# A change to a kernel

A Trainium2 kernel in raw Bass. Each change is traced through the code before it is run; then its result is given, and at the end why.

## The inputs

From the reference program:

~~~python
D_MODEL = 1024
BATCH = 1
SEQ = 512
DEPTH = 2
N_MIXERS = 2
N_GDN_LAYERS = (DEPTH + N_MIXERS - 1) // N_MIXERS
N_MLA_LAYERS = DEPTH // N_MIXERS
GDN_HEADS = 8
GDN_HEAD_DIM = 128
GDN_KEY_DIM = GDN_HEADS * GDN_HEAD_DIM
GDN_VALUE_DIM = GDN_HEADS * GDN_HEAD_DIM
GDN_CONV = 4
GDN_CHUNK = 64
GDN_IN = 2 * GDN_KEY_DIM + 2 * GDN_VALUE_DIM + 2 * GDN_HEADS
MLA_HEADS = 8
MLA_NOPE = 128
MLA_ROPE = 64
MLA_V = 128
MLA_Q_RANK = 384
MLA_KV_RANK = 256
MLA_IN = MLA_Q_RANK + MLA_KV_RANK + MLA_ROPE
ROPE_THETA = 10000.0
Q_BLOCK = 128
D_FF = ((8 * D_MODEL + 3 * 256 - 1) // (3 * 256)) * 256
N_MOD = 6
EPS = 1e-6
DEPTH_2 = 1
RET_HEADS = 4
RET_QK_DIM = 128
RET_V_DIM = 256
RET_CHUNK = 128
ATTN_Q_HEADS = 16
ATTN_KV_HEADS = 2
ATTN_HEAD_DIM = 64
WINDOW = 128
ATTN_BLOCK = 128
D_FF_2 = -(-8 * D_MODEL // (3 * 256)) * 256
RET_QK = RET_HEADS * RET_QK_DIM
RET_V = RET_HEADS * RET_V_DIM
ATTN_Q = ATTN_Q_HEADS * ATTN_HEAD_DIM
ATTN_KV = ATTN_KV_HEADS * ATTN_HEAD_DIM
def setup_inputs(seed=0):
    out = dict(first_inputs(seed))
    for name, value in second_inputs(seed + 1).items():
        if name != "x":
            out[name + "_2"] = value
    return out
def setup_inputs(seed=0):
    import zlib
    import numpy as np
    out = dict(_drawn_inputs(seed))
    spreads = {}
    factors = {'gdn_norm_g': 3.941,
     'mla_q_norm_g': 8.0,
     'mla_kv_norm_g': 7.739,
     'ln1_g_2': 3.765,
     'b_in_2': 2.796,
     'ret_norm_g_2': 8.0,
     'attn_sinks_2': 64.0,
     'ln2_g_2': 12.15,
     'lnf_g_2': 7.718}
    for name, (base, spread) in spreads.items():
        noise = np.random.default_rng([zlib.crc32(name.encode()), seed]).standard_normal(out[name].shape)
        drawn = base * np.exp(spread * noise) if base else spread * noise
        out[name] = __import__('jax').numpy.asarray(drawn.astype(out[name].dtype))
    for name, factor in factors.items():
        out[name] = (out[name] * factor).astype(out[name].dtype)
    return out
~~~

## The kernel

This version passes the check below. Parts that the changes do not touch are left out, as marked.

~~~python
import numpy as np
import concourse.bass as bass
from concourse import mybir
from contextlib import ExitStack
P = 128
DM, T, NT = 1024, 512, 4
KC = DM // P
SLAB = 2048
EPS = 1e-6
DFF = 2816
FA, FB = 16, 6
GH = 8
N_AB, N_GDN, N_OUT = 1, 16, 4
N_GUA, N_DNA, N_GUB, N_DNB = FA, KC, FB, KC // 2
N_FFN = N_GUA + N_DNA + N_GUB + N_DNB
N_MIN, N_MLA = 3, 16
N_RET, N_GR, N_KV, N_AQ, N_GA = 12, 8, 2, 4, 8
G_AB = 0
G_GDN = G_AB + N_AB
G_GOUT = G_GDN + N_GDN
G_FFN0 = G_GOUT + N_OUT
G_MIN = G_FFN0 + N_FFN
G_MLA = G_MIN + N_MIN
G_MOUT = G_MLA + N_MLA
G_FFN1 = G_MOUT + N_OUT
G_RET = G_FFN1 + N_FFN
G_GR = G_RET + N_RET
G_KV = G_GR + N_GR
G_AQ = G_KV + N_KV
G_GA = G_AQ + N_AQ
G_ROUT = G_GA + N_GA
G_FFN2 = G_ROUT + N_OUT
N_SLABS = G_FFN2 + N_FFN
ADA_L = 24
ADA_SKEW = 4
ADA0 = 8 - ADA_SKEW
ADA_P = 6
V = {}
def _vec(name, n, at=[0]):
    V[name] = at[0]
    at[0] += n
# ... lines 42 to 45 left out
NV = sum((8, 96, 16, 16, 96, 1, 1, 1, 3, 2, 8, 8, 42, 8, 8, 8, 16, 1, 4, 2, 1, 4))
C_ID, C_ONE, C_NEG, C_CAUS = 0, 128, 256, 384
NC_ = 512
class Chain:
    def __init__(self, eng, sem):
        self.eng, self.sem, self.base, self.at, self.i, self.per = eng, sem, 0, 0, None, 0
    def enter(self, i, per):
        self.i, self.per, self.at = i, per, 0
    def leave(self, n):
        assert self.at == self.per, (self.at, self.per)
        self.base, self.at, self.i = self.base + n * self.per, 0, None
    def link(self, ins):
        ins.then_inc(self.sem, 1)
        if self.i is None:
            self.base += 1
            self.eng.wait_ge(self.sem, self.base)
        else:
            self.at += 1
            self.eng.wait_ge(self.sem, self.i * self.per + (self.base + self.at))
class Slab:
    def __init__(self, b, i=None, step=0):
        self.b, self.i, self.step, self.slot = b, i, step, b % 2
    def plus(self, k):
        return self.b + k if self.i is None else self.i * self.step + (self.b + k)
    def prior(self, k=0, times=1):
        n = ((self.b - self.slot) // 2 + k) * times
        return n if self.i is None else self.i * (self.step // 2 * times) + n
    def next(self, k=1):
        return Slab(self.b + k, self.i, self.step)
def at(base, i=None, step=0):
    return base if i is None else i * step + base
def loop(eng, n, body, chain=None, per=0):
    with eng.Fori(0, n) as i:
        if chain:
            chain.enter(i, per)
        body(i)
    if chain:
        chain.leave(n)
def build(nc, slabs, ada, vecs, consts, masks, rope, vbias, pos, xin, out):
    fp32, f32r, i32 = mybir.dt.float32, mybir.dt.float32r, mybir.dt.int32
    ALU, ACT, AX = mybir.AluOpType, mybir.ActivationFunctionType, mybir.AxisListType
    V_, S_, T_ = nc.vector, nc.scalar, nc.tensor
    ctx = ExitStack()
    with ctx:
        def sb(name, shape, dt=fp32, scope=ctx):
            return scope.enter_context(nc.sbuf_tensor(name, shape, dt))
        def sem(name):
            return ctx.enter_context(nc.semaphore(name))
# ... lines 94 to 108 left out
        D = [ctx.enter_context(nc.psum_tensor(f"D{i}", [P, 2, T], fp32)) for i in range(4)]
# ... lines 110 to 137 left out
        bcast = nc.dram_tensor("bcast", (3 * GH, T), fp32, kind="Internal").ap()
# ... lines 139 to 166 left out
        TAB = 7 * T
# ... lines 168 to 226 left out
        def h_batch(pe, hb):
            return lambda k: pe.wait_ge(h_ready, KC * hb + k + 1)
# ... lines 229 to 242 left out
        def split_hi(act, s, n=SLAB):
            act.wait_ge(slab_in[s.slot], s.prior(1, 16))
            if s.b >= 2:
                act.wait_ge(slab_done, s.plus(-1))
            S_.activation(hi[s.slot][:, 0:n], raw[s.slot][:, 0:n], ACT.Copy).then_inc(hi_ready, 1)
        def split_lo(dve, s, n=SLAB):
            dve.wait_ge(hi_ready, s.plus(1))
            V_.tensor_tensor(lo[s.slot][:, 0:n], raw[s.slot][:, 0:n], hi[s.slot][:, 0:n],
                             ALU.subtract).then_inc(lo_ready, 1)
        def ada_chunks(pool, chain, a):
            r3 = adar[a.slot].rearrange("p (k n) -> p k n", k=KC)
            pool.wait_ge(ada_in[a.slot], a.prior(1, 16))
            chain.link(nc.gpsimd.tensor_tensor(r3, r3, cact[:].unsqueeze(2).to_broadcast([P, KC, 2 * P]), ALU.mult))
            for n in (4, 2, 1):
                last = nc.gpsimd.tensor_tensor(r3[:, 0:n], r3[:, 0:n], r3[:, n:2 * n], ALU.add)
                if n > 1:
                    chain.link(last)
            last.then_inc(ada_sum, 1)
        def ada_pool(pool, chain):
            def body(i):
                for j in range(2):
                    ada_chunks(pool, chain, Slab(ADA0 + j, i, 2))
            loop(pool, (2 * ADA_L - 8) // 2, body, chain, 6)
        ADA_FIRST = ((0, 4), (1, 5), (2, 6), (3, 7))
# ... lines 267 to 269 left out
        def row_summed(eng, g, h):
            eng.wait_ge(go_done if g % 2 else ada_done, g // 2 * 2 + h + 1)
# ... lines 272 to 287 left out
        def first_cols_pe(pe, g, h):
            pe.wait_ge(row_ready, 2 * g + h + 1)
            for m in range(2):
                last = T_.matmul(first_bank[g][:, 2 * h + m:2 * h + m + 1], st[:, 2 * h + m, :], ones[:, 0:1],
                                 start=True, stop=True)
            last.then_inc(first_col, 1)
        def first_act(act, g):
            for h in range(2):
                row_summed(act, g, h)
                S_.activation(st[:, 2 * h:2 * h + 2, :].rearrange("p a n -> p (a n)"), row_bank[h],
                              ACT.Copy).then_inc(row_ready, 1)
        def load_first(sp, g):
            for h in range(2):
                src = ada[ADA_FIRST[g][h], :, :]
                if g % 2:
                    if g > 1:
                        sp.wait_ge(go_done, h + 1)
                    sp.dma_start(go[:, 4 * h:4 * h + 4, :].rearrange("p c t -> p (c t)"), src).then_inc(go_in[h], 16)
                else:
                    if g > 1:
                        sp.wait_ge(ada_done, h + 1)
                    sp.dma_start(adar[h][:], src).then_inc(ada_in[h], 16)
# ... lines 310 to 331 left out
        def ada_pe(pe, a, wait_mod=0):
            if wait_mod:
                pe.wait_ge(mod_ready, wait_mod)
            pe.wait_ge(ada_sum, a.plus(1 - ADA0))
            for m in range(2):
                last = T_.matmul(D[3][:, 1, bass.ds(at(2 * (a.b + ADA_SKEW) + m, a.i, 2 * a.step), 1)],
                                 adar[a.slot][:, m * P:(m + 1) * P], ones[:, 0:1], start=True, stop=True)
            last.then_inc(ada_done, 1)
        def load_slab(sp, s, src=None):
            if s.b >= 2:
                sp.wait_ge(lo_ready, s.plus(-1))
            sp.dma_start(raw[s.slot][:], slabs[bass.ds(s.plus(0), 1), :, :].rearrange("a p n -> p (a n)")
                         if s.i is not None else slabs[s.b if src is None else src, :, :]).then_inc(slab_in[s.slot], 16)
        def load_ada(sp, a):
            if a.b >= 2:
                sp.wait_ge(ada_done, a.plus(-1))
            sp.dma_start(adar[a.slot][:], ada[bass.ds(a.plus(ADA_SKEW), 1), :, :].rearrange("a p n -> p (a n)")
                         ).then_inc(ada_in[a.slot], 16)
        PLAIN, FINAL = (0, 5), (1, 2, 3, 4, 6, 7)
        def norm_pe(pe, n, nsq, chunks=range(KC)):
            for c in chunks:
                pe.wait_ge(sq_ready, KC * PLAIN.index(n) + c + 1)
                last = T_.matmul(D[2][:, 0, :], ones, nsq[:, c % 2, :], start=(c == 0), stop=(c == KC - 1))
                last.then_inc(sq_used, 1)
        def x_normed(n):
            return lambda eng: eng.wait_ge(xg_ready, KC * n)
        def x_written(eng, g):
            for s in (Slab(g - 1), Slab(g - 2)):
                eng.wait_ge(bank_free[s.slot], s.prior(1))
        def square(act, n, nsq, c):
            if c >= 2 or n:
                act.wait_ge(sq_used, KC * PLAIN.index(n) + c - 1)
            S_.activation(nsq[:, c % 2, :], x[:, c, :], ACT.Square, scale=DM ** -0.5).then_inc(sq_ready, 1)
# ... lines 365 to 393 left out
        def norm_x_dve(dve, n, nrs, gain):
            dve.wait_ge(rms_ready, 2 * n + 2)
            for c in range(KC):
                V_.scalar_tensor_tensor(out=x[:, c, :], in0=x[:, c, :], scalar=gain(c), in1=nrs,
                                        op0=ALU.mult, op1=ALU.mult).then_inc(xg_ready, 1)
        def to_h_act(act, src):
            for c in range(KC):
                S_.activation(hH[:, c, :], src[:, c, :], ACT.Copy).then_inc(hh_ready, 1)
        def to_h_dve(dve, hb, src):
            for c in range(KC):
                dve.wait_ge(hh_ready, KC * hb + c + 1)
                V_.tensor_tensor(hL[:, c, :], src[:, c, :], hH[:, c, :], ALU.subtract).then_inc(h_ready, 1)
        def add_chunk(s, m, c, gate):
            xc = x[:, bass.ds(c, 1), :].rearrange("p a n -> p (a n)")
            return V_.scalar_tensor_tensor(out=xc, in0=D[s.slot][:, m, :], scalar=gate(c) if gate else 1.0, in1=xc,
                                           op0=ALU.mult, op1=ALU.add)
        def add_act(act, base, n):
            def body(i):
                for j in range(2):
                    split_hi(act, Slab(base + j + 2, i, 2))
            loop(act, n // 2, body)
        def add_dve(dve, base, n, nt, gate):
            def body(i):
                for j in range(2):
                    s = Slab(base + j, i, 2)
                    dve.wait_ge(slab_done, s.plus(1))
                    for m in range(nt):
                        last = add_chunk(s, m, at(nt * j + m, i, 2 * nt), gate)
                    last.then_inc(bank_free[s.slot], 1)
                    split_lo(dve, s.next(2))
            loop(dve, n // 2, body)
# ... lines 425 to 437 left out
        def final_act(act, base, f):
            for j in range(N_OUT):
                s = Slab(base + j)
                if j + 2 <= N_OUT:
                    split_hi(act, s.next(2))
                to = sg if j else af
                if j >= 2:
                    act.wait_ge(fold_ready, 3 * f + j - 1)
                act.wait_ge(x_added, N_OUT * f + j + 1)
                S_.activation(to[:, 0, :], x[:, 2 * j, :], ACT.Square, scale=DM ** -0.5).then_inc(fsq_ready, 1)
                act.wait_ge(bank_free[s.slot], s.prior(1))
                S_.activation(to[:, 1, :], x[:, 2 * j + 1, :], ACT.Square, scale=DM ** -0.5).then_inc(fsq_ready, 1)
# ... lines 450 to 463 left out
        MD = lambda layer, part: 48 * layer + KC * part
        def gain_cols(chain, norm, src, layer, part):
            chain.link(V_.scalar_tensor_tensor(
                out=gsc[:, KC * norm:KC * norm + KC], in0=mod[:, MD(layer, part):MD(layer, part) + KC], scalar=1.0,
                in1=vec[:, V[src] + KC * layer:V[src] + KC * layer + KC], op0=ALU.add, op1=ALU.mult))
        def mod_dve(dve, chain, lo_, hi_, ada_n):
            dve.wait_ge(ada_done, ada_n)
            V_.tensor_tensor(mod[:, lo_:hi_], D[3][:, 1, lo_:hi_], vec[:, V["ada_b"] + lo_:V["ada_b"] + hi_],
                             ALU.add).then_inc(mod_ready, 1)
        PAIR = 4
# ... lines 474 to 481 left out
        def over(ap, n=NT):
            return ap.unsqueeze(1).to_broadcast([P, n, P])
        W = D[3][:, 0, :]
        Q_SEQ = lambda x: 1 if x == 0 else 3 * x + 1
        K_SEQ = lambda x: 2 if x == 0 else 3 * x + 2
        V_SEQ = lambda x: 3 * x + 3
        GATE_SEQ = lambda x: 13 + x
        SEQ = {}
# ... lines 490 to 492 left out
        def unit_done(eng, s, m):
            if m == 0:
                eng.wait_ge(gg["half_done"], s)
            else:
                eng.wait_ge(slab_done, s + 1)
        def unit_free(eng, s, m):
            if m == 0:
                eng.wait_ge(gg["half_free"], s)
            else:
                eng.wait_ge(bank_free[s % 2], Slab(s).prior(1))
        def freed(s, m):
            return gg["half_free"] if m == 0 else bank_free[s % 2]
        unit_bank = lambda s, m: D[0 if s == K_SEQ(0) else 1][:, m, :]
        def rows_dve_1(dve, chain):
            L = chain.link
            a_, u_ = rtmp[:, 0, :], rtmp[:, 1, :]
            beta = rows[:, 1, :]
            dve.wait_ge(slab_done, 1)
            L(V_.tensor_scalar(a_, D[0][0:GH, 0, :], vec[0:GH, V["dt_b"]:V["dt_b"] + 1], None, ALU.add))
            L(V_.tensor_copy(beta, D[0][0:GH, 1, :]))
            V_.scalar_tensor_tensor(out=u_, in0=a_, scalar=-1.0, in1=a_, op0=ALU.mult, op1=ALU.max).then_inc(bank_free[0], 1)
        def rows_dve_2(dve, chain):
            L = chain.link
            u_, w_ = rtmp[:, 1, :], rtmp[:, 2, :]
            gc, dl = rows[:, 0, :], rows[:, 2, :]
            dve.wait_ge(gg["row"], 2)
            L(V_.tensor_scalar(w_, u_, 1.0, None, ALU.add))
            L(V_.tensor_copy(gc, w_))
            L(V_.tensor_scalar(dl, w_, 1.0, None, ALU.subtract))
            V_.tensor_scalar(w_, dl, 0.0, None, ALU.is_equal).then_inc(gg["rowd"], 1)
        def rows_dve_3(dve, chain):
            L = chain.link
# ... lines 525 to 542 left out
        def rows_dve_4(dve):
            beta, nbe, w_ = rows[:, 1, :], rows[:, 3, :], rtmp[:, 2, :]
            dve.wait_ge(gg["row"], 5)
            V_.scalar_tensor_tensor(out=nbe, in0=beta, scalar=-1.0, in1=w_, op0=ALU.mult,
                                    op1=ALU.mult).then_inc(gg["rowd"], 1)
        def tsc_dve(dve):
            dve.wait_ge(gg["rowp"], 1)
            V_.tensor_copy(tsc[:].rearrange("p a t h -> p (a t h)"), W[:, 0:4 * NT * GH]).then_inc(gg["tsc"], 1)
            dve.wait_ge(gg["tsc"], 1)
        def rows_pe(pe):
            pe.wait_ge(gg["rowd"], 3)
            for a in range(4):
                for t in range(NT):
                    o = (a * NT + t) * GH
                    last = T_.transpose(W[:, o:o + GH], rows[:, a, t * P:t * P + P], ident[0:GH, 0:GH])
            last.then_inc(gg["rowp"], 1)
        def rows_out(sp):
            sp.wait_ge(gg["row"], 5)
            sp.dma_start(bcast[0:GH, :], rows[:, 0, :]).then_inc(gg["row_out"], 16)
            sp.dma_start(bcast[GH:2 * GH, :], rows[:, 1, :]).then_inc(gg["row_out"], 16)
            sp.dma_start(bcast[2 * GH:3 * GH, :], rtmp[:, 2, :]).then_inc(gg["row_out"], 16)
            sp.wait_ge(gg["row_out"], 48)
        def row_in(sp, dst, kind, x, done):
            for m in range(2):
                h = kind * GH + 2 * x + m
                sp.dma_start(dst[:, m, :], bcast[h:h + 1, :].to_broadcast([P, T])).then_inc(gg[done], 16)
        def gdn_act(act):
            w = lambda n, k: act.wait_ge(gg[n], k)
            def silu(t_, s, m):
                unit_free(act, s, m)
                S_.activation(t_[:, m, :], t_[:, m, :], ACT.Silu).then_inc(gg["act"], 1)
            def acted(n):
                w("act", n)
            def square_unit(t_, f_, m, n):
                acted(n)
                S_.activation(f_[:, m, :], t_[:, m, :], ACT.Square).then_inc(gg["fsq"], 1)
            def log_unit(f_, m, n):
                w("ssq", n)
                S_.activation(f_[:, m, :], W, ACT.Ln, bias=eps).then_inc(gg["fln"], 1)
            def exp_pair(f_, n):
                w("fln", n)
                S_.activation(f_[:], f_[:], ACT.Exp, scale=-0.5).then_inc(gg["fex"], 1)
            def decay(x):
                w("dtd", x + 1)
                S_.activation(dt[:], dt[:], ACT.Exp).then_inc(gg["dte"], 1)
# ... lines 588 to 628 left out
                def gate(g, m):
                    s = GATE_SEQ(g)
                    unit_done(act, s, m)
                    if g:
                        w("gog", 2 * (g - 1) + m + 1)
                    else:
                        w("qdd", 3)
                    S_.activation(gs[:, m, :], unit_bank(s, m), ACT.Silu).then_inc(freed(s, m), 1)
                def pb_copy(lv, m):
                    w("pp", 12 * p + 2 * (lv - 1) + m + 1)
                    S_.activation(pb[:, m, :], D[0][:, m, :], ACT.Copy).then_inc(gg["pb"], 1)
                def zz_copy(lv, m):
                    w("xt", 14 * p + 2 * lv + m + 1)
                    S_.activation(zi[:, m, :], D[2][:, m, :], ACT.Copy).then_inc(gg["zz"], 1)
                def level(lv):
                    for m in range(2):
                        pb_copy(lv, m)
                        if lv > 1:
                            zz_copy(lv - 1, m)
                def vn_copy(t):
                    w("vp", NT * p + t + 1)
                    S_.activation(vn[:], D[0][:, :, 0:P], ACT.Copy).then_inc(gg["vn"], 1)
                def to_h(c):
                    act.wait_ge(slab_done, GATE_SEQ(3) + 1)
                    w("gog", c + 1)
                    if c >= 6:
                        w("gof", c - 2)
                    S_.activation(hH[:, c, :], go[:, c, :], ACT.Copy).then_inc(hh_ready, 1)
# ... lines 657 to 742 left out
        def gdn_dve(dve, chain):
            L = chain.link
# ... lines 745 to 758 left out
            def gaps(x):
                w("gc_in", 32 * (x + 1))
                for m in range(2):
                    gcj = tsc[:, 0, :, 2 * x + m:2 * x + m + 1].to_broadcast([P, NT, P])
                    last = V_.tensor_tensor(half_t(dt, m), half_t(dt, m), gcj, ALU.subtract)
                L(last)
                V_.tensor_tensor(dt[:].rearrange("p m (t n) -> p (m t) n", t=NT),
                                 dt[:].rearrange("p m (t n) -> p (m t) n", t=NT), over(neg, 2 * NT),
                                 ALU.min).then_inc(gg["dtd"], 1)
            def beta_decay(x):
                w("dte", x + 1)
                w("be_in", 32 * (x + 1))
                V_.tensor_tensor(dtb[:], dtb[:], dt[:], ALU.mult).then_inc(gg["dtb"], 1)
            def q_norm(x):
                t_ = qs[x % 2]
                w("act", 6 * x + 2)
                w("fex", 2 * x + 1)
                V_.scalar_tensor_tensor(out=t_[:], in0=t_[:], scalar=P ** -0.5, in1=fs[:], op0=ALU.mult,
                                        op1=ALU.mult).then_inc(gg["qn"], 1)
            def k_norm(x):
                w("act", 6 * x + 4)
                w("fex", 2 * x + 2)
                V_.tensor_tensor(ks[:], ks[:], (fs if x else xi)[:], ALU.mult).then_inc(gg["kn"], 1)
            rows_dve_1(dve, chain)
            split_lo(dve, Slab(2))
            rows_dve_2(dve, chain)
            for m in range(2):
                conv(qs[0], 0, 0, 1, m)
            rows_dve_3(dve, chain)
            split_lo(dve, Slab(3))
            rows_dve_4(dve)
            for m in range(2):
                conv(ks, 1, 0, 2, m)
            tsc_dve(dve)
            split_lo(dve, Slab(4))
            conv(vs, 2, 0, 3, 0)
            gaps(0)
            q_norm(0)
            conv(vs, 2, 0, 3, 1)
            beta_decay(0)
            k_norm(0)
            split_lo(dve, Slab(5))
            conv(qs[1], 0, 1, 4, 0)
            dve.wait_ge(lvl_in, 16)
            for p in range(GH // 2):
                x = p + 1
                front = x < GH // 2
                gs = qs[0]
                head = lambda a, m: tsc[:, a, :, 2 * p + m:2 * p + m + 1].to_broadcast([P, NT, P])
                def level(lv):
                    for m in range(2):
                        w("qq", 12 * p + 2 * (lv - 1) + m + 1)
                        V_.copy_predicated(half_t(xi, m), over(lvl[:, lv * P:lv * P + P]),
                                           half_t(D[2], m)).then_inc(gg["xx"], 1)
                def k_turned(m):
                    w("kt", 2 * p + m + 1)
                    kw = W.rearrange("p (t n) -> p t n", t=NT)
                    V_.tensor_tensor(half_t(kbT, m), kw, head(3, m), ALU.mult)
                    V_.tensor_tensor(half_t(kdT, m), kw, head(2, m), ALU.mult).then_inc(gg["kd"], 1)
                def v_turned(m):
                    w("vt", 2 * p + m + 1)
                    if p:
                        w("gof", p)
                    V_.tensor_tensor(half_t(vT, m), W.rearrange("p (t n) -> p t n", t=NT), head(1, m),
                                     ALU.mult).then_inc(gg["vd"], 1)
                def gated(g, m):
                    unit_free(dve, GATE_SEQ(g), m)
                    if g < 3:
                        w("gof", g + 1)
                    V_.tensor_tensor(go[:, 2 * g + m, :], go[:, 2 * g + m, :], gs[:, m, :],
                                     ALU.mult).then_inc(gg["gog"], 1)
                def to_h(c):
                    dve.wait_ge(hh_ready, KC + c + 1)
                    V_.tensor_tensor(hL[:, c, :], go[:, c, :], hH[:, c, :], ALU.subtract).then_inc(h_ready, 1)
                def state(t):
                    w("stp", 3 * p + t + 1)
                    for m in range(2):
                        if t == 0:
                            last = V_.tensor_copy(st[:, m], D[0][:, m, P:2 * P])
                        else:
                            last = V_.scalar_tensor_tensor(out=st[:, 2 * (t % 2) + m], in0=st[:, 2 * ((t - 1) % 2) + m],
                                                           scalar=egl[:, m, t:t + 1], in1=D[0][:, m, P:2 * P],
                                                           op0=ALU.mult, op1=ALU.add)
                    last.then_inc(gg["st"], 1)
                    w("st", 3 * p + t + 1)
                if p:
                    w("op", p)
                L(V_.tensor_copy(zi[:].rearrange("p m (t n) -> p (m t) n", t=NT), over(ident, 2 * NT)))
                w("dtb", p + 1)
                for m in range(2):
                    w("gram", 2 * p + m + 1)
                    V_.scalar_tensor_tensor(out=up[:, m, :], in0=D[0][:, m, :], scalar=-1.0, in1=dtb[:, m, :],
                                            op0=ALU.mult, op1=ALU.mult).then_inc(gg["up"], 1)
                for m in range(2):
                    w("up", 2 * p + m + 1)
                    V_.copy_predicated(half_t(zi, m), over(lvl[:, 0:P]), half_t(up, m)).then_inc(gg["xx"], 1)
                k_turned(0)
                w("qk", p + 1)
                V_.tensor_tensor(att[:], D[2][:], dt[:], ALU.mult).then_inc(gg["att"], 1)
                if front:
                    conv(qs[x % 2], 0, x, Q_SEQ(x), 1)
                level(1)
                k_turned(1)
                w("eg_in", 32 * (p + 1))
                L(V_.tensor_copy(egl[:], qd[:].rearrange("p m (t n) -> p m t n", t=NT)[:, :, :, P - 1]))
                w("qn", p + 1)
                V_.tensor_tensor(qd[:], qs[p % 2][:], qd[:], ALU.mult).then_inc(gg["qdd"], 1)
                if p:
                    w("oex", 2 * p)
                    V_.tensor_tensor(go[:, 2 * p - 2:2 * p, :], go[:, 2 * p - 2:2 * p, :], vT[:],
                                     ALU.mult).then_inc(gg["gof"], 1)
                split_lo(dve, Slab(6 + 3 * p))
                level(2)
                if front:
                    conv(ks, 1, x, K_SEQ(x), 0)
                else:
                    gated(0, 0)
                    gated(0, 1)
                v_turned(0)
                level(3)
                v_turned(1)
                if not front:
                    gated(1, 0)
                level(4)
                if front:
                    conv(ks, 1, x, K_SEQ(x), 1)
                else:
                    gated(1, 1)
                split_lo(dve, Slab(7 + 3 * p))
                level(5)
                level(6)
                if front:
                    q_norm(x)
                    conv(vs, 2, x, V_SEQ(x), 0)
                else:
                    gated(2, 0)
                    gated(2, 1)
                state(0)
                if front:
                    gaps(x)
                state(1)
                if front:
                    conv(vs, 2, x, V_SEQ(x), 1)
                state(2)
                split_lo(dve, Slab(8 + 3 * p))
                if front:
                    beta_decay(x)
                    k_norm(x)
                if p < 2:
                    conv(qs[p % 2], 0, p + 2, Q_SEQ(p + 2), 0)
            for c in range(2):
                to_h(c)
            for m in range(2):
                w("osq", 16)
                gated(3, m)
            for c in range(2, 6):
                to_h(c)
            for m in range(2):
                w("oex", 7 + m)
                w("gog", 7 + m)
                V_.tensor_tensor(go[:, 6 + m, :], go[:, 6 + m, :], vT[:, m, :], ALU.mult).then_inc(gg["gof"], 1)
            for c in range(6, KC):
                to_h(c)
        def product_steps(pe, seqs):
            for s in seqs:
                pe.wait_ge(lo_ready, s + 1)
                for m in range(2):
                    if s == K_SEQ(0):
                        pe.wait_ge(bank_free[0], 1)
                    elif s > 1:
                        unit_free(pe, s - 1 if s > 3 else 1, m)
                    o = unit_bank(s, m)
                    for k in range(KC):
                        c = slice((k * 2 + m) * P, (k * 2 + m + 1) * P)
                        T_.matmul(o, lo[s % 2][:, c], hH[:, k, :], start=(k == 0), stop=False)
                        T_.matmul(o, hi[s % 2][:, c], hL[:, k, :], start=False, stop=False)
                        last = T_.matmul(o, hi[s % 2][:, c], hH[:, k, :], start=False, stop=(k == KC - 1))
                        if k == KC - 1:
                            last.then_inc(slab_done if m else gg["half_done"], 1)
                        yield
        def gdn_pe(pe):
            w = lambda n, k: pe.wait_ge(gg[n], k)
            ahead = product_steps(pe, range(1, 17))
            def fill(n):
                for _ in range(n):
                    next(ahead)
            def sum_squares(f_, m, n):
                w("fsq", n)
                T_.matmul(W, ones, f_[:, m, :], start=True, stop=True).then_inc(gg["ssq"], 1)
            fill(32)
            rows_pe(pe)
            fill(8)
            w("tsc", 1)
            sum_squares(fs, 0, 1)
            fill(4)
            w("fln", 1)
            sum_squares(fs, 1, 2)
            fill(4)
            w("fln", 2)
            sum_squares(xi, 0, 3)
            fill(4)
            w("fln", 3)
            sum_squares(xi, 1, 4)
            fill(12)
            for p in range(GH // 2):
                x = p + 1
                front = x < GH // 2
                qp = qs[p % 2]
                ada_at = lambda j: ada_pe(pe, Slab(ADA0 + ADA_P * p + j))
                lv_fill = 2 if front else 3
                def turn(lv, m, to):
                    for b in heads[m]:
                        last = T_.transpose(blk(to, b), blk(xi if lv else zi, b), ident)
                    last.then_inc(gg["xt"], 1)
                w("kn", p + 1)
                for m in range(2):
                    for b in heads[m]:
                        last = T_.matmul(blk(D[0], b), blk(ks, b), blk(ks, b), start=True, stop=True)
                    last.then_inc(gg["gram"], 1)
                if p:
                    w("oln", 2 * p)
                else:
                    w("fln", 4)
                for b in heads[0]:
                    last = T_.transpose(W[:, b * P:b * P + P], blk(ks, b), ident)
                last.then_inc(gg["kt"], 1)
                w("qn", p + 1)
                if p:
                    w("osq", 4 * p)
                for b in range(2 * NT):
                    last = T_.matmul(blk(D[2], b), blk(ks, b), blk(qp, b), start=True, stop=True)
                last.then_inc(gg["qk"], 1)
                fill(3)
                for m in range(2):
                    w("xx", 14 * p + m + 1)
                    turn(0, m, D[0])
                w("kd", 2 * p + 1)
                for b in heads[1]:
                    last = T_.transpose(W[:, (b - NT) * P:(b - NT) * P + P], blk(ks, b), ident)
                last.then_inc(gg["kt"], 1)
                fill(2)
                for lv in range(1, 7):
                    for m in range(2):
                        if lv == 1:
                            w("xi", 2 * p + m + 1)
                        else:
                            w("xx", 14 * p + 2 * (lv - 1) + m + 1)
                        for b in heads[m]:
                            last = T_.matmul(blk(D[0], b), blk(up, b), blk(xi, b), start=True, stop=True)
                        last.then_inc(gg["pp"], 1)
                        if lv > 1:
                            turn(lv - 1, m, D[2])
                    if lv in (2, 3):
                        m = lv - 2
                        w("act", 6 * p + 5 + m)
                        if m == 0:
                            w("kd", 2 * p + 2)
                        else:
                            w("vd", 2 * p + 1)
                        for b in heads[m]:
                            last = T_.transpose(W[:, (b % NT) * P:(b % NT) * P + P], blk(vs, b), ident)
                        last.then_inc(gg["vt"], 1)
                    elif lv == 4 and front:
                        w("vd", 2 * p + 2)
                        sum_squares(fs, 0, 4 * x + 1)
                    elif lv == 5 and front:
                        w("fln", 4 * x + 1)
                        sum_squares(fs, 1, 4 * x + 2)
                    fill(lv_fill)
                    for m in range(2):
                        w("pb", 12 * p + 2 * (lv - 1) + m + 1)
                        if lv == 1:
                            w("att", p + 1)
                        else:
                            w("zz", 12 * p + 2 * (lv - 2) + m + 1)
                        for b in heads[m]:
                            last = T_.matmul(blk(D[2], b), blk(zi, b), blk(pb, b), start=True, stop=True)
                        last.then_inc(gg["qq"], 1)
                    if lv in (1, 3, 5):
                        ada_at(lv // 2)
                    fill(lv_fill)
                for m in range(2):
                    w("xx", 14 * p + 13 + m)
                    turn(6, m, D[2])
                fill(1 if front else 0)
                w("zz", 12 * p + 12)
                w("kd", 2 * p + 2)
                for b in range(2 * NT):
                    last = T_.matmul(blk(D[2], b), blk(kbT, b), blk(zi, b), start=True, stop=True)
                last.then_inc(gg["wtp"], 1)
                w("vd", 2 * p + 2)
                for t in range(NT):
                    if t:
                        w("st", 3 * p + t)
                    for m in range(2):
                        b = m * NT + t
                        last = T_.matmul(D[0][:, m, 0:P], blk(zi, b), blk(vT, b), start=True, stop=(t == 0))
                        if t:
                            last = T_.matmul(D[0][:, m, 0:P], blk(pb, b), st[:, 2 * ((t - 1) % 2) + m], start=False,
                                             stop=True)
                    last.then_inc(gg["vp"], 1)
                    if t == 1 and front:
                        w("fln", 4 * x + 2)
                        sum_squares(fs, 0, 4 * x + 3)
                    if t == 2 and front:
                        w("fln", 4 * x + 3)
                        sum_squares(fs, 1, 4 * x + 4)
                    fill(2 if front or t < 2 else 0)
                    if t == 0:
                        w("wt", p + 1)
                    w("vn", NT * p + t + 1)
                    if t < NT - 1:
                        for m in range(2):
                            last = T_.matmul(D[0][:, m, P:2 * P], blk(kdT, m * NT + t), vn[:, m], start=True, stop=True)
                        last.then_inc(gg["stp"], 1)
                    if t == 1:
                        w("qdd", p + 1)
                    for m in range(2):
                        b = m * NT + t
                        if t:
                            T_.matmul(blk(D[2], b), st[:, 2 * ((t - 1) % 2) + m], blk(qd, b), start=True, stop=False)
                        last = T_.matmul(blk(D[2], b), vn[:, m], blk(att, b), start=(t == 0), stop=True)
                    if t in (0, 2):
                        ada_at(3 + t // 2)
                    if front:
                        fill(2)
                    elif t < 2:
                        fill(2 - t)
                last.then_inc(gg["op"], 1)
                if front:
                    fill(1)
                ada_at(5)
                for m in range(2):
                    w("osq", 4 * p + 2 * m + 1)
                    if front:
                        w("fln", 4 * x + 4) if m == 0 else w("oln", 2 * p + 1)
                    to = D[0][:, 1, :] if not front and m else W
                    T_.matmul(to, ones, up[:, m, :], start=True, stop=True).then_inc(gg["oss"], 1)
                    if front:
                        fill(1 - m)
        def linear_pe(pe, base, n, kc, nt, H, L, ready, ada_base=None):
            per = 2 if ada_base is None else 4
            def body(i):
                for j in range(per):
                    s = Slab(base + j + (per if i is not None else 0), i, per)
                    if i is None and j == 0:
                        product_first(pe, s, kc, nt, H, L, ready)
                    else:
                        product(pe, s, kc, nt, H, L)
                    if per == 4:
                        ada_pe(pe, Slab(ada_base + j + (4 if i is not None else 0), i, 4), 1)
            body(None)
            loop(pe, n // per - 1, body)
        def ffn_pe(pe, base, f, hb, n, ada_base=None):
            hidden = lambda off: lambda k: pe.wait_ge(aL_ready, 11 * f + off + k // 2 + 1) if k % 2 == 0 else None
            linear_pe(pe, base, N_GUA, KC, 2, hH, hL, h_batch(pe, hb), ada_base)
            linear_pe(pe, base + N_GUA, N_DNA, FA, 1, aH, aL, hidden(0))
            base += N_GUA + N_DNA
            linear_pe(pe, base, N_GUB, KC, 2, hH, hL, h_batch(pe, hb))
            final_pe(pe, base + N_GUB, FB, aH, aL, hidden(FA // 2), n)
        def ffn_act(act, base, f, nf):
            for ng, nd in ((N_GUA, N_DNA), (N_GUB, N_DNB)):
                def body(i):
                    s = Slab(base, i, 2)
                    act.wait_ge(slab_done, s.plus(1))
                    S_.activation(sg[:], D[s.slot][:], ACT.Silu).then_inc(bank_free[s.slot], 1)
                    split_hi(act, s.next(2))
                    u = s.next()
                    act.wait_ge(bank_free[u.slot], u.prior(1))
                    S_.activation(aH[:, bass.ds(at(0, i, 2), 2), :], af[:], ACT.Copy).then_inc(aH_ready, 1)
                    split_hi(act, u.next(2))
                loop(act, ng // 2, body)
                if nd == N_DNA:
                    add_act(act, base + ng, nd)
                else:
                    final_act(act, base + ng, nf)
                base += ng + nd
        def ffn_dve(dve, base, f, gate):
            for part, (ng, nd) in enumerate(((N_GUA, N_DNA), (N_GUB, N_DNB))):
                def body(i):
                    s = Slab(base, i, 2)
                    u = s.next()
                    split_lo(dve, s.next(2))
                    dve.wait_ge(slab_done, u.plus(1))
                    dve.wait_ge(bank_free[s.slot], s.prior(1))
                    V_.tensor_tensor(af[:], sg[:], D[u.slot][:], ALU.mult).then_inc(bank_free[u.slot], 1)
                    dve.wait_ge(aH_ready, at(11 * f + part * FA // 2 + 1, i, 1))
                    two = bass.ds(at(0, i, 2), 2)
                    V_.tensor_tensor(aL[:, two, :], af[:], aH[:, two, :], ALU.subtract).then_inc(aL_ready, 1)
                    split_lo(dve, u.next(2))
                loop(dve, ng // 2, body)
                if nd == N_DNA:
                    add_dve(dve, base + ng, nd, 1, gate)
                else:
                    final_dve(dve, base + ng, gate, 2 * f + 1)
                base += ng + nd
        ms = {n: sem("m_" + n) for n in ("ang", "trig", "sq", "ss", "rs", "cn", "cH", "cL", "ksw", "kr", "sw", "qr", "sc",
                                         "mx", "ex", "pn", "tr", "pt", "pv")}
        MS = (128 + 64) ** -0.5
        MAGIC = 12582912.0
        PI = float(np.float32(np.pi)) - 2.4e-7
        C1, C2 = 6.28125, 0.0019350051879882812
        C3 = 2 * np.pi - C1 - C2
        csq = (qn[:, 0], qn[:, 1], kn[:, 0], kn[:, 1], pT[:, 0])
        def angles_dve(dve, chain):
            L = chain.link
            dve.wait_ge(tab_in, 32)
            L(V_.tensor_copy(qr0[:], posi[:]))
            L(V_.tensor_scalar(qr0[:], qr0[:], vec[:, V["freq"]:V["freq"] + 1], None, ALU.mult))
            for dst, turn in ((msin, 0.0), (mcos, 0.25)):
                L(V_.tensor_scalar(qr[:], qr0[:], float(0.5 / np.pi), turn, ALU.mult, ALU.add))
                L(V_.tensor_scalar(qr[:], qr[:], MAGIC, None, ALU.add))
                L(V_.tensor_scalar(qr[:], qr[:], -MAGIC, None, ALU.add))
                L(V_.scalar_tensor_tensor(out=dst[:], in0=qr[:], scalar=-C1, in1=qr0[:], op0=ALU.mult, op1=ALU.add))
                L(V_.scalar_tensor_tensor(out=dst[:], in0=qr[:], scalar=-C2, in1=dst[:], op0=ALU.mult, op1=ALU.add))
                L(V_.scalar_tensor_tensor(out=dst[:], in0=qr[:], scalar=-C3, in1=dst[:], op0=ALU.mult, op1=ALU.add))
                L(V_.tensor_scalar(dst[:], dst[:], 2 * np.pi * turn, PI, ALU.add, ALU.min))
                V_.tensor_scalar(dst[:], dst[:], -PI, None, ALU.max).then_inc(ms["ang"], 1)
        def mla_in_pe(pe):
            product_first(pe, Slab(G_MIN), KC, 2, hH, hL, h_batch(pe, 3))
            for j in range(1, N_MIN):
                product(pe, Slab(G_MIN + j), KC, 2, hH, hL)
            for c in range(5):
                pe.wait_ge(ms["sq"], c + 1)
                last = T_.matmul(D[2][:, c // 3, :], ones, csq[c], start=(c in (0, 3)), stop=(c in (2, 4)))
            last.then_inc(ms["ss"], 1)
            pe.wait_ge(tab_in, 32)
            T_.matmul(D[3][:, 0, :], swp[:, 0:P], craw[:, 5, :], start=True, stop=True).then_inc(ms["ksw"], 1)
            pe.wait_ge(ms["cL"], 5)
        def mla_in_act(act):
            for j in range(N_MIN):
                s = Slab(G_MIN + j)
                act.wait_ge(slab_done, s.plus(1))
                S_.activation(craw[:, 2 * j:2 * j + 2], D[s.slot][:], ACT.Copy).then_inc(bank_free[s.slot], 1)
                if j + 2 <= N_MIN:
                    split_hi(act, s.next(2))
            for j in range(N_MIN):
                s = Slab(G_MIN + j)
                act.wait_ge(bank_free[s.slot], s.prior(1))
            for c in range(5):
                S_.activation(csq[c], craw[:, c, :], ACT.Square,
                              scale=(3 if c < 3 else 2) ** -0.5 * P ** -0.5).then_inc(ms["sq"], 1)
            act.wait_ge(ms["ss"], 1)
            S_.activation(pr[:], D[2][:], ACT.Ln, bias=eps).then_inc(ms["rs"], 1)
            act.wait_ge(ms["rs"], 1)
            S_.activation(pr[:], pr[:], ACT.Exp, scale=-0.5).then_inc(ms["rs"], 1)
            for c in range(5):
                act.wait_ge(ms["cn"], c + 1)
                S_.activation(cH[:, c, :], craw[:, c, :], ACT.Copy).then_inc(ms["cH"], 1)
            act.wait_ge(ms["ang"], 2)
            S_.activation(mcos[:], mcos[:], ACT.Sin).then_inc(ms["trig"], 1)
            S_.activation(msin[:], msin[:], ACT.Sin, scale=vec[:, V["freq"] + 1:V["freq"] + 2]).then_inc(ms["trig"], 1)
        def mla_in_dve(dve, chain):
            for j in range(2, N_MIN + 1):
                split_lo(dve, Slab(G_MIN + j))
            angles_dve(dve, chain)
            dve.wait_ge(ms["rs"], 2)
            gain = [vec[:, V["q_g"] + c:V["q_g"] + c + 1] for c in range(3)]
            gain += [vec[:, V["kv_g"] + c:V["kv_g"] + c + 1] for c in range(2)]
            for c in range(5):
                V_.scalar_tensor_tensor(out=craw[:, c, :], in0=craw[:, c, :], scalar=gain[c], in1=pr[:, c // 3, :],
                                        op0=ALU.mult, op1=ALU.mult).then_inc(ms["cn"], 1)
            for c in range(5):
                dve.wait_ge(ms["cH"], c + 1)
                V_.tensor_tensor(cL[:, c, :], craw[:, c, :], cH[:, c, :], ALU.subtract).then_inc(ms["cL"], 1)
            dve.wait_ge(ms["trig"], 2)
            dve.wait_ge(ms["ksw"], 1)
            chain.link(V_.tensor_tensor(krp[:], craw[:, 5, :], mcos[:], ALU.mult))
            chain.link(V_.tensor_tensor(qr0[:], D[3][:, 0, :], msin[:], ALU.mult))
            V_.tensor_tensor(krp[:], krp[:], qr0[:], ALU.add).then_inc(ms["kr"], 1)
        U = 2 * NT
        KV_W = 4 * P
        mxs, sums = small[:, 8:8 + U], small[:, 16:16 + U]
        def mla_pe(pe, hb):
            def q_product(s, between={}):
                product(pe, s, 3, 2, cH[:, 0:3], cL[:, 0:3], between)
            def body(p, last_pair=False):
                w = lambda n, k, per: pe.wait_ge(ms[n], at(k, p, per))
                s = Slab(G_MLA, p, PAIR)
                product(pe, s.next(1), 3, 1, cH[:, 0:3], cL[:, 0:3])
                product(pe, s.next(2), 2, 2, cH[:, 3:5], cL[:, 3:5])
# ... lines 1240 to 1320 left out
        def mla_dve(dve, chain, hb):
            def body(p):
                L = chain.link
# ... lines 1324 to 1358 left out
        HS = 3
        b_col = lambda o, i=None, step=0: vec[:, bass.ds(at(V["b_in"] + o, i, step), 1)]
        pairs = lambda ap: ap.unsqueeze(1).to_broadcast([P, 2, T])
        def rope_dve(chain, dst, raw_, cos_, sin_):
            V_.tensor_tensor(dst[:], raw_[:], pairs(cos_), ALU.mult)
            chain.link(V_.tensor_tensor(tm2[:], D[2][:], pairs(sin_), ALU.mult))
            return V_.tensor_tensor(dst[:], dst[:], tm2[:], ALU.add)
# ... lines 1366 to 1370 left out
                    def swap():
                        pe.wait_ge(bank_free[s.slot], s.prior(1))
                        for e in range(2):
                            last = T_.matmul(D[2][:, e, :], swp[:, P:2 * P], qk[:, e, :], start=True, stop=True)
                        last.then_inc(rs_["sw"], 1)
                    def over_features(a, src, b):
                        w(a)
                        for e in range(2):
                            last = T_.matmul(D[3][:, 1, :], ones, src[:, e, :], start=(e == 0), stop=(e == 1))
                        last.then_inc(rs_[b], 1)
# ... lines 1381 to 1441 left out
        def ret_dve(dve, chain):
            def body(i):
                L = chain.link
# ... lines 1445 to 1494 left out
        def merge_pe(pe, base, H, L):
            def body(i):
                product(pe, Slab(base + 1, i, 2), KC, 2, H, L)
                product(pe, Slab(base + 2, i, 2), KC, 2, hH, hL)
            loop(pe, N_OUT - 1, body)
            product(pe, Slab(base + 2 * N_OUT - 1), KC, 2, H, L)
        def merge_act(act, base, bias0):
            def body(i):
                s = Slab(base, i, 2)
                u = s.next()
                act.wait_ge(slab_done, s.plus(1))
                for m in range(2):
                    last = S_.activation(qk[:, m, :], D[s.slot][:, m, :], ACT.Sigmoid, bias=b_col(bias0 + m, i, 2))
                last.then_inc(bank_free[s.slot], 1)
                split_hi(act, u.next())
                act.wait_ge(bank_free[u.slot], u.prior(1))
                split_hi(act, u.next(2))
            loop(act, N_OUT, body)
# ... lines 1513 to 1530 left out
        AS = 64 ** -0.5
        AU = 4
        def kv_pe(pe):
            s = Slab(G_KV)
            product(pe, s, KC, 2, hH, hL)
            pe.wait_ge(bank_free[s.slot], s.prior(1))
            for e in range(2):
                last = T_.matmul(D[2][:, e, :], swp[:, 0:P], qk[:, e, :], start=True, stop=True)
            last.then_inc(as_["sw"], 1)
            product_t(pe, s.next(), KC, hH, hL, P)
        def kv_act(act):
            s = Slab(G_KV)
            act.wait_ge(slab_done, s.plus(1))
            for e in range(2):
                last = S_.activation(qk[:, e, :], D[s.slot][:, e, :], ACT.Identity, bias=b_col(24 + e))
            last.then_inc(bank_free[s.slot], 1)
            split_hi(act, s.next(2))
        def kv_dve(dve, chain):
            s = Slab(G_KV)
            dve.wait_ge(as_["sw"], 1)
            rope_dve(chain, kks, qk, acos, asin).then_inc(as_["kk"], 1)
            split_lo(dve, s.next(2))
            dve.wait_ge(slab_done, s.plus(2))
            V_.tensor_tensor(av[:, :, 0:P], D[s.next().slot].rearrange("p a (b n) -> p (a b) n", b=2)[:, :, 0:P],
                             vb[:, 8 * P:9 * P].unsqueeze(1).to_broadcast([P, NT, P]),
                             ALU.add).then_inc(bank_free[s.next().slot], 1)
            dve.wait_ge(as_["kk"], 1)
            dve.wait_ge(bank_free[s.next().slot], s.next().prior(1))
# ... lines 1559 to 1584 left out
                    def turn(v):
                        w("pn", v + 1, AU)
                        if v:
                            w("pt", v, AU)
                        for b in range(NT):
                            for k in range(2):
                                last = T_.transpose(four(D[2])[:, b, k * P:k * P + P],
                                                    four(prb[v % 2])[:, b, k * P:k * P + P], ident)
                        last.then_inc(as_["tr"], 1)
# ... lines 1594 to 1633 left out
                    def exps(v):
                        k = v % 2
                        w("mx", v + 1, AU)
                        if v >= 2:
                            w("tr", v - 1, AU)
                        for b in range(NT):
                            S_.activation(four(prb[k])[:, b, :], four(sco[k])[:, b, :], ACT.Exp,
                                          bias=amx[k][:, b:b + 1], accum_out=asum[k][:, b:b + 1])
                        S_.activation(aes[k], aes[k], ACT.Exp).then_inc(as_["ex"], 1)
# ... lines 1643 to 1654 left out
        def swa_dve(dve, chain):
            def body(i):
                L = chain.link
# ... lines 1658 to 1755 left out
            def both(g, a, n, per, ada_per):
                def body(i):
                    k = 0
                    for j in range(per):
                        load_slab(sp, Slab(g + j, i, per))
                        for _ in range(ada_per[j]):
                            load_ada(sp, Slab(a + k, i, sum(ada_per)))
                            k += 1
                loop(sp, n, body)
            def alone(g, n):
                def body(i):
                    for j in range(2):
                        load_slab(sp, Slab(g + j, i, 2))
                loop(sp, n // 2, body)
                if n % 2:
                    load_slab(sp, Slab(g + n - 1))
# ... lines 1772 to 1815 left out
        def _(pool):
            chain = Chain(pool, pool_chain)
            pool.wait_ge(cact_ready, 1)
            pool.wait_ge(gg["tsc"], 1)
            ada_pool(pool, chain)
# ... lines 1821 to 1909 left out
def _slab(cols):
    k, n = cols.shape
    a = cols.reshape(k // P, P, n).transpose(1, 0, 2).reshape(P, -1)
    return np.pad(a, ((0, 0), (0, SLAB - a.shape[1])))
def _cols(w, n=2 * P):
    return [_slab(w[:, c:c + n]) for c in range(0, w.shape[1], n)]
def _ffn(wg, wu, wd):
    out = []
    for lo_, hi_ in ((0, FA), (FA, FA + FB)):
        g, u = (_cols(w[:, lo_ * P:hi_ * P]) for w in (wg, wu))
        for a, b in zip(g, u):
            out += [a, b]
        out += _cols(wd[lo_ * P:hi_ * P], P if lo_ == 0 else 2 * P)
    return out
# ... lines 1924 to 1989 left out
def _constants():
    j, i = np.arange(P)[:, None], np.arange(P)[None]
    return np.concatenate([np.eye(P), np.ones((P, P)), np.where(j <= i, 0, -1e30), np.where(i <= j, 0, -1e30)],
                          1).astype(np.float32)
def _levels():
    i, j = np.arange(P)[:, None], np.arange(P)[None]
    m = [(i // (2 * b) == j // (2 * b)) & (i % (2 * b) >= b) & (j % (2 * b) < b) for b in (1, 2, 4, 8, 16, 32, 64)]
    m[0] = m[0].T
    return np.concatenate(m, 1).astype(np.int32)
# ... lines 1999 to 2016 left out
def kernel(**inputs):
# ... lines 2018 to 2033 left out
    args = [nc.dram_tensor(f"in_{n}", a.shape, mybir.dt.from_np(a.dtype), kind="ExternalInput").ap()
            for n, a in arrays.items()]
    out = nc.dram_tensor("out", (P, KC, T), mybir.dt.float32, kind="ExternalOutput").ap()
# ... lines 2037 to 2040 left out
~~~

## The check

Each version is built for the chip and then run in the instruction-level simulator with its race detector on. The run must end, and the outputs must be finite and agree with the reference within bounds. A version can fail by a data race, a semaphore race, a deadlock, NaN or inf, wrong values, a read of memory that it has not written, or a refusal by the build. The simulator fills memory that was never written with NaN and refuses most reads of bytes that still belong to an earlier tile.

## Change 1, to the kernel above

~~~diff
--- before.py
+++ after.py
@@ -965,7 +965,7 @@
                 front = x < GH // 2
                 qp = qs[p % 2]
                 ada_at = lambda j: ada_pe(pe, Slab(ADA0 + ADA_P * p + j))
-                lv_fill = 2 if front else 3
+                lv_fill = (4, 0) if front else (6, 0)
                 def turn(lv, m, to):
                     for b in heads[m]:
                         last = T_.transpose(blk(to, b), blk(xi if lv else zi, b), ident)
@@ -1024,7 +1024,7 @@
                     elif lv == 5 and front:
                         w("fln", 4 * x + 1)
                         sum_squares(fs, 1, 4 * x + 2)
-                    fill(lv_fill)
+                    fill(lv_fill[0])
                     for m in range(2):
                         w("pb", 12 * p + 2 * (lv - 1) + m + 1)
                         if lv == 1:
@@ -1036,7 +1036,7 @@
                         last.then_inc(gg["qq"], 1)
                     if lv in (1, 3, 5):
                         ada_at(lv // 2)
-                    fill(lv_fill)
+                    fill(lv_fill[1])
                 for m in range(2):
                     w("xx", 14 * p + 13 + m)
                     turn(6, m, D[2])
~~~

### Trace

1. The diff, hunk by hunk.
 - Hunk 1: `lv_fill` becomes a pair, `(4, 0)` for p = 0..2 and `(6, 0)` for p = 3.
 - Hunk 2: the fill between the `pp` and `qq` matmuls of a level now draws 4 or 6 steps instead of 2 or 3.
 - Hunk 3: the fill after `qq` and `ada_at` draws 0.
 - Touched: the place of `product_steps` work (D[1], `half_done`, `slab_done`, waits on `lo_ready`, `half_free`, `bank_free`) in the PE queue. No buffer, shape or bank index changes.

2. Step numbering. `range(1, 17)` × 2 halves × 8 k gives 256 steps. Waits occur only at the first k of a half, and `lo_ready` only at m = 0. The prologue draws 32+8+4+4+4+12 = 64, so s = 1..4 are finished. A front pair draws 3+2+6·4+1+16+1+1 = 48, the same as before. Pair 3 draws 3+2+36+4+3 = 48. The total is 64+4·48 = 256, so the generator never runs dry.

3. Front pairs, offsets 0..47. The fills before the levels take 0–4, lv1 takes 5–8, lv2 9–12, lv3 13–16, lv4 17–20, lv5 21–24, lv6 25–28. Half starts at 8, 16 and 24 used to follow their level's `qq`; now they precede it. Does any of them need that `qq`?

4. p = 0, offset 8: s = 5, m = 1, with `unit_free(pe, 4, 1)`. Its consumer is `conv(qs[x % 2], 0, x, Q_SEQ(x), 1)`, which stands before `level(1)` on DVE and after `w("qk", p + 1)`, already issued by PE. The inside of `conv` is left out; its place in the queue closes this.

5. Offset 16: s = 6, m = 0. `lo_ready` 7 comes from `split_lo(dve, Slab(6 + 3 * p))`, and `unit_free(5, 0)` from `conv(ks, 1, x, K_SEQ(x), 0)`. Both stand before `level(3)`; they need `qq` of lv1 and lv2 only, which PE has issued. Offset 24 needs `conv(ks, 1, x, K_SEQ(x), 1)`, after `level(4)` and before `level(5)`. Both hold on the DVE side. Offsets 16 and 24 also move ahead of `ada_at(1)` and `ada_at(2)`; the SP order of slab and ada loads is left out, so that link for offset 16 stays open.

6. Middle trip p = 2: s = 11, 12, with 13 starting at offset 32 in the t loop. The moved starts are again `K_SEQ(3)` and `V_SEQ(3)`, so step 5 applies.

7. Last trip, p = 3, s = 14, 15, 16. Offsets: 0–4 before the levels, lv1 5–10, lv2 11–16, lv3 17–22, lv4 23–28, lv5 29–34, lv6 35–40. Half starts in the levels are 8 (s 14, m 1), 16 (s 15, m 0), 24, 32, 40. Formerly lv2 was 11–13, then `qq`, then 14–16. Now offset 16 is the sixth step of `fill(lv_fill[0])` in lv2, ahead of lv2's `qq`.

8. Is that start satisfiable there? For s = 15, m = 0, PE executes `unit_free(pe, s - 1 if s > 3 else 1, m)`, that is `eng.wait_ge(gg["half_free"], 14)`. Unit 14 is `GATE_SEQ(1)`, and its m = 0 half is freed by `gate(1, 0)` on ACT through `.then_inc(freed(s, m), 1)`. Before its activation, `gate` waits `w("gog", 2 * (g - 1) + m + 1)` = `gog` ≥ 1.

9. Who raises `gog` first? Only `gated` increments it, and `gated(0, 0)` is its first call. On DVE with `front` false, the order is `split_lo(dve, Slab(6 + 3 * p))`, `level(2)`, then `gated(0, 0)`. `level(2)` waits `w("qq", 12 * p + 2 * (lv - 1) + m + 1)` = 39 and 40. Through lv1 of p = 3, `qq` is 36+2 = 38. Values 39 and 40 come from lv2's `qq` matmuls, now behind offset 16 in PE's stream.

10. The cycle: PE waits `half_free` 14, ACT's `gate(1, 0)` waits `gog` 1, DVE's `level(2)` waits `qq` 39, and PE has not reached that matmul. The architecture overview in the Trainium skill gives each engine its own instruction stream, synchronised only by semaphores, and each wait here sits in its stream. ACT's unseen order cannot help: wherever `gate(1, 0)` stands, it needs `gog` 1. Before the change, offset 16 followed `qq` 39 and 40, so the chain could finish.

11. Remaining moved starts of p = 3. Offset 8 needs `gate(0, 1)`, which waits only `qdd` 3 and `slab_done` 14; its place on ACT is left out. Offset 32 needs `gate(2, 0)`, hence `gog` 3 from `gated(1, 0)`, before `level(4)`; that is satisfied before lv5's `qq`. Offset 40 needs `gate(2, 1)`, hence `gog` 4 from `gated(1, 1)`, before `level(5)`. Offset 16 is the fault.

12. Weighing: totals and addresses are unchanged, and the moved front-pair steps have their DVE producers earlier. The cycle in pair 3, level 2 needs no particular timing. The forecast is a hang, certain on every schedule.

Verdict before the run: it deadlocks (chance of passing: 3 in 100).

### Result

The version deadlocked.

~~~text
DeadlockException: Deadlock detected!
simulate(): machine quiescent with 19 timeline(s) still parked — deadlock:
  core 0 I-10564: parked on SemWait { wait: SyncWait { sync_type: semaphore, id: 156, ant_name: Some("g_qq"), wait_mode: sem_ge_imm, wait_value: Some(39), wait_reg: None }, receive_overhead_ns: 7 }
  core 0 I-185: parked on SemWait { wait: SyncWait { sync_type: semaphore, id: 110, ant_name: Some("ada_done"), wait_mode: sem_ge_imm, wait_value: Some(24), wait_reg: None }, receive_overhead_ns: 0 }
  core 0 I-2329: parked on SemWait { wait: SyncWait { sync_type: semaphore, id: 145, ant_name: Some("g_half_free"), wait_mode: sem_ge_imm, wait_value: Some(14), wait_reg: None }, receive_overhead_ns: 29 }
  core 0 I-8123: parked on SemWait { wait: SyncWait { sync_type: semaphore, id: 104, ant_name: Some("ada_in1"), wait_mode: sem_ge_reg, wait_value: None, wait_reg: Some("Pool_tmp_8104") }, receive_overhead_ns: 35 }
  core 0 I-8654: parked on SemWait { wait: SyncWait { sync_type: semaphore, id: 174, ant_name: Some("g_gog"), wait_mode: sem_ge_imm, wait_value: Some(1), wait_reg: None }, receive_overhead_ns: 8 }
[cut]
~~~

## Trying a fix

Step 10 found this cycle: `g_half_free` 14 is PE's wait, `g_gog` 1 ACT's, `g_qq` 39 DVE's. The output is cut; `ada_done` 24 and `ada_in1` are downstream, awaiting `ada_at(1)`. Offset 16 must follow level 2's `qq`; pair 3 alone needs other counts.

~~~diff
--- before.py
+++ after.py
@@ -966,5 +966,5 @@
                 qp = qs[p % 2]
                 ada_at = lambda j: ada_pe(pe, Slab(ADA0 + ADA_P * p + j))
-                lv_fill = (4, 0) if front else (6, 0)
+                lv_fill = ((4, 0),) * 6 if front else ((6, 0), (5, 1), (6, 0), (6, 0), (3, 3), (5, 1))
                 def turn(lv, m, to):
                     for b in heads[m]:
@@ -1025,5 +1025,5 @@
                         w("fln", 4 * x + 1)
                         sum_squares(fs, 1, 4 * x + 2)
-                    fill(lv_fill[0])
+                    fill(lv_fill[lv - 1][0])
                     for m in range(2):
                         w("pb", 12 * p + 2 * (lv - 1) + m + 1)
@@ -1037,5 +1037,5 @@
                     if lv in (1, 3, 5):
                         ada_at(lv // 2)
-                    fill(lv_fill[1])
+                    fill(lv_fill[lv - 1][1])
                 for m in range(2):
                     w("xx", 14 * p + 13 + m)
~~~

Pair 3 still draws 36 steps in its levels. Offsets 16, 32 and 40 again follow the `qq` of levels 2, 5 and 6, as in the passing kernel. Offset 8 stays early, and the run got past it, as it did past all front pairs. The other moved steps start no half and so contain no wait. The small risk is a left-out consumer sensitive to an earlier completion of a half, which seems unlikely because its increments keep their order. Chance of passing: 95 in 100.

The patched version passed the check.

The run confirms that pair 3 ends with one of level 2's six steps held behind `qq`; the patched version was not run on a chip. The patch cures the fault. It gives up the early place of that step, of level 5's last three and of level 6's last. No run tested the level 5 and 6 counts alone. Step 11 finds the `gog` count behind each of those starts reachable early, but ACT's place for `gate(2, 0)` and `gate(2, 1)` is left out, so whether these two starts had to move back is not settled. That `ada_done` and `ada_in1` await `ada_at(1)` is likely, since the load order is left out.

## Why change 1 failed

The rule that decides the case is that a wait on an in-order queue must not need work queued behind it. It comes from the code's wait order. Before the change, the first fill of level 2 ended at offset 13, so the start at 16 followed `qq`. The Trainium skill's hang page lists unsatisfiable waits as a cause, so a chip would hang too (not run).

The trace in hindsight. The forecast of a deadlock was right, and steps 7 to 10 decided it. Step 4 rested on the left-out `conv`, step 5 left the SP load order open, and step 11 left ACT's place for `gate(0, 1)` open. The patched version keeps `(4, 0)` for the front pairs and the early offset 8 in pair 3, so in the simulator its pass settles those doubts. It puts offsets 32 and 40 back behind their `qq`, so step 11's reading of those two was not tested.

To carry over. When filler work moves ahead of an instruction on an in-order queue, find every filler step that contains a wait and follow each wait through the other engines, to see whether it needs that same instruction; check the last, differently consumed pair separately.
